# A change to a kernel

A Trainium2 kernel in Tile for eight cores. Each change is traced through the code before it is run; then its result is given, and at the end why.

## The inputs

From the reference program:

~~~python
D_MODEL = 2048
BATCH = 1
SEQ = 256
DEPTH = 1
CHUNK = 64
Q_BLOCK = 128
CONV_WIDTH = D_MODEL // 2
CONV_GROUPS = 8
CONV_K = 3
V_DIM = 128
N_HEADS = (D_MODEL - CONV_WIDTH) // V_DIM
QK_NOPE = 128
QK_ROPE = 64
Q_RANK = 768
KV_RANK = 512
ATTN_WIDTH = N_HEADS * V_DIM
MIX_WIDTH = CONV_WIDTH + ATTN_WIDTH
IN_WIDTH = 3 * CONV_WIDTH + Q_RANK + KV_RANK + QK_ROPE
D_FF = 4 * D_MODEL
ROPE_THETA = 10000.0
EPS = 1e-6
NEG_INF = -1e30
kernel_name = "hybrid_conv_mla_sandwich_block"
_drawn_inputs = setup_float32
def setup_float32(seed: int = 0) -> dict:
    key = jax.random.key(0)
    ks = jax.random.split(key, 17)
    def w(k, shape, fan_in):
        return jax.random.normal(k, shape, jnp.float32) * (fan_in ** -0.5)
    def gain(k, n):
        return 1.0 + 0.05 * jax.random.normal(k, (DEPTH, n), jnp.float32)
    return {
        "x": jax.random.normal(ks[0], (BATCH, SEQ, D_MODEL), jnp.float32),
        "pre_mix_g": gain(ks[1], D_MODEL),
        "w_in": w(ks[2], (DEPTH, D_MODEL, IN_WIDTH), D_MODEL),
        "conv_w": w(ks[3], (DEPTH, CONV_K, CONV_WIDTH), CONV_K),
        "q_norm_g": gain(ks[4], Q_RANK),
        "w_uq": w(ks[5], (DEPTH, Q_RANK, N_HEADS * (QK_NOPE + QK_ROPE)), Q_RANK),
        "kv_norm_g": gain(ks[6], KV_RANK),
        "w_ukv": w(ks[7], (DEPTH, KV_RANK, N_HEADS * (QK_NOPE + V_DIM)), KV_RANK),
        "conv_out_g": gain(ks[8], CONV_WIDTH),
        "attn_out_g": gain(ks[9], ATTN_WIDTH),
        "w_o": w(ks[10], (DEPTH, MIX_WIDTH, D_MODEL), MIX_WIDTH),
        "post_mix_g": gain(ks[11], D_MODEL),
        "pre_mlp_g": gain(ks[12], D_MODEL),
        "w_up": w(ks[13], (DEPTH, D_MODEL, D_FF), D_MODEL),
        "w_down": w(ks[14], (DEPTH, D_FF, D_MODEL), D_FF),
        "post_mlp_g": gain(ks[15], D_MODEL),
    }
def setup_float32(seed=0):
    import zlib
    import numpy as np
    out = dict(_drawn_inputs(seed))
    spreads = {}
    factors = {}
    for name, (base, spread) in spreads.items():
        noise = np.random.default_rng([zlib.crc32(name.encode()), seed]).standard_normal(out[name].shape)
        drawn = base * np.exp(spread * noise) if base else spread * noise
        out[name] = __import__('jax').numpy.asarray(drawn.astype(out[name].dtype))
    for name, factor in factors.items():
        out[name] = (out[name] * factor).astype(out[name].dtype)
    return out
def setup_inputs():
    return {k: jnp.asarray(v).astype(jnp.bfloat16) for k, v in setup_float32(0).items()}
~~~

## The kernel

This version passes the check below. Parts that the changes do not touch are left out, as marked.

~~~python
import contextlib
import math
import numpy as np
import ml_dtypes
import concourse.bass as bass
from concourse import mybir
BF = mybir.dt.bfloat16
F32 = mybir.dt.float32
ACTF = mybir.ActivationFunctionType
ALU = mybir.AluOpType
AX = mybir.AxisListType
ET = mybir.EngineType
ALL = ("core_a", "core_b", "hbm")
EPS = 1e-6
def input_shard_spec():
    return {
        "conv_w": (None, None, ALL),
        "w_uq": (None, None, ALL),
# ... lines 19 to 23 left out
        "w_up": (None, None, ALL),
        "w_down": (None, ALL, None),
    }
def _consts():
# ... lines 28 to 30 left out
    def put(g, name, arr):
        r, c = arr.shape
# ... lines 33 to 43 left out
    dup = np.zeros((84, 128), np.float32)
    swp = np.zeros((84, 128), np.float32)
    for j in range(64):
        for h in (0, 64):
            dup[20 + j, h + j] = 1
            swp[20 + (j + 32) % 64, h + j] = 1
    put(0, "dup", dup)
    put(0, "swp", swp)
    put(0, "cosd", np.concatenate([cos64, cos64], 0))
    put(0, "sind", np.concatenate([sin64, sin64], 0))
# ... lines 54 to 59 left out
    put(1, "sel2", (q[:, None] // 8 == q[None, :] // 8).astype(np.float32))
    put(1, "e8", (np.arange(8)[:, None] == q[None, :] % 8).astype(np.float32))
    put(1, "e16", (q[:, None] // 8 == np.arange(16)[None, :]).astype(np.float32))
    f = np.zeros((16, 256), np.float32)
    f[0:16:2, 0:128] = 1.0
    f[1:16:2, 128:256] = 1.0
    sc = np.zeros((8, 84, 2), np.float32)
    cbs = [np.concatenate(parts[g], 1).astype(ml_dtypes.bfloat16) for g in range(2)]
    mk = np.zeros((8, 84, 4), np.float32)
    for c in range(8):
        for j in range(2):
            for q in range(84):
                g = 168 * c + 84 * j + q
                mk[c, q, 2 * j + 0] = g < 768
                mk[c, q, 2 * j + 1] = 768 <= g < 1280
                sc[c, q, j] = 768 ** -0.5 if g < 768 else 512 ** -0.5
    return cbs, lay, f.astype(ml_dtypes.bfloat16), sc, mk.astype(ml_dtypes.bfloat16)
def kernel(tc, ins, outs):
    nc = tc.nc
    cb_np, lay, f_np, sc_np, mk_np = _consts()
    d_id = nc.inline_tensor(np.eye(128, dtype=np.float32).astype(ml_dtypes.bfloat16), name="c_ident")
    d_cb = [nc.inline_tensor(cb_np[g], name=f"c_bf{g}") for g in range(2)]
    d_sqk = nc.inline_tensor(f_np, name="c_sqk")
    d_sc = nc.inline_tensor(sc_np, name="c_sc")
    d_mk = nc.inline_tensor(mk_np, name="c_mk")
    out = outs[0]
    x = ins["x"]
    G8 = [list(range(8))]
    def sync_dep(a, b):
        tc.add_manual_dep(a.ins, b.ins.name, mybir.DependencyInfo(mybir.DependencyClass.Sync, mybir.DependencyReason.DATA), reason="pace")
    with contextlib.ExitStack() as stack:
        sb = stack.enter_context(tc.sbuf_pool(name="sb", bufs=1))
        pp = stack.enter_context(tc.psum_pool(name="ps", bufs=1))
        early = contextlib.ExitStack()
        cur = [early.enter_context(tc.sbuf_pool(name="early", bufs=1))]
        def M(name, shape, dt=BF):
            return sb.tile(shape, dt, name=name)
        def S(name, shape, dt=BF, tag=None):
# ... lines 98 to 112 stand in the diff
        nc.scalar.dma_start(out=grow1[:], in_=ins["pre_mix_g"][0, :].rearrange("(k p) -> k p", p=128))
        nc.scalar.dma_start(out=ident[:], in_=d_id[:, :])
        nc.scalar.preload_act_table_set("natural_log_exp_and_others")
        xs = [S(f"x{h}", [128, 2048]) for h in range(2)]
        for h in range(2):
            for q in range(2):
                nc.sync.dma_start(out=xs[h][:, q * 1024:(q + 1) * 1024], in_=x[0, h * 128:(h + 1) * 128, q * 1024:(q + 1) * 1024])
        pid = nc.sync.partition_id()
        pidv = nc.vector.partition_id()
        chain = []
        def ld(o, i, depth=4):
            d = nc.sync.dma_start(out=o, in_=i)
            if len(chain) >= depth:
                sync_dep(d, chain[-depth])
            chain.append(d)
            return d
        wc = S("wc", [128, 16, 256])
        for q in (3, 0, 1, 2):
            nc.sync.dma_start(out=wc[:, q * 4:(q + 1) * 4, :], in_=ins["w_in"][0, q * 512:(q + 1) * 512, bass.ds(pid * 168 + 2984, 256)].rearrange("(k p) f -> p k f", p=128))
        mk = S("mk", [84, 4])
        nc.sync.dma_start(out=mk[:], in_=d_mk[bass.ds(pid, 1), :, :].rearrange("o p f -> (o p) f"))
        sqs = S("sqs", [84, 2], F32)
        nc.sync.dma_start(out=sqs[:], in_=d_sc[bass.ds(pid, 1), :, :].rearrange("o p f -> (o p) f"))
        wq = S("wq", [84, 10, 256])
        wkv = S("wkv", [84, 7, 256])
# ... lines 138 to 155 stand in the diff
        ld(cb[1][:], d_cb[1][:, :])
        xo = M("xo", [128, 2, 256])
        for h in range(2):
            nc.sync.dma_start(out=xo[:, h, :], in_=x[0, bass.ds(pid * 16 + 128 * h, 16), :].rearrange("t (j f) -> (t j) f", j=8))
        gpr = M("gpr", [8, 256])
# ... lines 161 to 167 stand in the diff
        eps = M("eps", [128, 1], F32)
        nc.gpsimd.memset(eps[:], EPS)
        eps2 = M("eps2", [128, 1], F32)
        nc.gpsimd.memset(eps2[:], EPS * EPS)
        zero = M("zero", [128, 1], F32)
        nc.gpsimd.memset(zero[:], 0.0)
        lsc = M("lsc", [128, 1], F32)
        nc.gpsimd.memset(lsc[:], 0.5 * math.log(1.0 / 192.0))
        grow2 = S("grow2", [24, 128])
        nc.gpsimd.memset(grow2[:], 0.0)
        grq = S("grq", [1, 1344])
        nc.gpsimd.memset(grq[:, 1280:1344], 1.0)
        nc.gpsimd.dma_start(out=grq[:, 0:768], in_=ins["q_norm_g"][:, :])
        nc.gpsimd.dma_start(out=grq[:, 768:1280], in_=ins["kv_norm_g"][:, :])
        nc.gpsimd.dma_start(out=grow2[0:16, :], in_=ins["pre_mlp_g"][0, :].rearrange("(k p) -> k p", p=128))
        nc.gpsimd.dma_start(out=grow2[16:18, :], in_=ins["post_mix_g"][0, :].rearrange("(k p) -> k p", p=128))
        nc.gpsimd.dma_start(out=grow2[18:19, :], in_=ins["conv_out_g"][:, :])
        nc.gpsimd.dma_start(out=grow2[19:20, :], in_=ins["attn_out_g"][:, :])
# ... lines 186 to 193 stand in the diff
        nc.gpsimd.dma_start(out=wq[0:12, 9, 0:192], in_=ins["w_uq"][0, 756:768, :])
        nc.gpsimd.dma_start(out=wkv[12:84, 0, :], in_=ins["w_ukv"][0, 0:72, :])
        nc.gpsimd.dma_start(out=wkv[0:20, 6, :], in_=ins["w_ukv"][0, 492:512, :])
        mlr = M("mlr", [1, 384])
        nc.gpsimd.memset(mlr[:], 0.0)
        nc.gpsimd.memset(mlr[:, 0:64], 1.0)
        nc.gpsimd.memset(mlr[:, 320:384], -1e30)
        def C(name):
            g, a, b, r = lay[name]
            return cb[g][:r, a:b]
        cnt = [0]
        def rsqrt(o, i, scale, n=128, bias=None, p0=0):
            cnt[0] += 1
            t = S(f"lnt{cnt[0]}", [128, o.shape[-1]], F32, tag="lnt%d_%d" % (o.shape[-1], cnt[0] % 2))
            nc.scalar.activation(t[p0:p0 + n, :], i, ACTF.Ln, bias=eps[p0:p0 + n, :], scale=scale)
            if bias is None:
# ... lines 210 to 216 stand in the diff
            inc = cc.remote_dma_broadcast_einops(dst, src, remote_sem=s, **{kind: pat})
            cc.wait_inc(s, inc, acquire=[dst])
        def warm(b, n, w=128):
            pw = P(b, [128, 128])
            for _ in range(n):
                nc.tensor.matmul(pw[:, 0:w], ones[:], ones[:, 0:w], start=True, stop=True)
        warm(6, 32)
        gps = P(7, [128, 16], BF)
# ... lines 225 to 231 stand in the diff
        tb = [P(b, [128, 4, 256], BF) for b in range(4)]
# ... lines 233 to 490 stand in the diff
            ks = slice(k0, k1)
            n = (k1 - k0) // 2
            ygk = yg[h][:, :, 0:128].bitcast(BF).rearrange("p r (a f) -> p r a f", a=2)
            hv = hts[h][:, ks, :].rearrange("p (r a) f -> p r a f", a=2)
            nc.vector.tensor_tensor(hv, ygk[:, k0 // 2:k1 // 2, :, :], Rys[h][:].unsqueeze(1).unsqueeze(1).broadcast_to([128, n, 2, 128]), ALU.mult)
# ... lines 496 to 502 stand in the diff
                    nc.tensor.matmul(pb[h][m // 4][:, m % 4, :], wup[:, k, m * 128:(m + 1) * 128], hts[h][:, k, :], start=(k == 0 and m % 4 == 0), stop=(k == 15), skip_group_check=True)
        def act_fn(h):
            a = S(f"act{h}", [128, 8, 128])
            rl = S(f"rl{h}", [128, 8, 128])
            for g in range(2):
                gs = slice(4 * g, 4 * g + 4)
# ... lines 509 to 519 stand in the diff
        h2_mul(0, 0, 2)
        h2_mul(0, 2, 6)
        h2_add(0, 0, 2)
        h2_mul(0, 6, 10)
        h2_add(0, 2, 6)
        up_mm(0, 0, 4)
        h2_st(1)
        h2_mul(0, 10, 16)
        h2_add(0, 6, 10)
        h2_mul(1, 0, 2)
        h2_add(0, 10, 16)
        h2_mul(1, 2, 6)
        h2_add(1, 0, 2)
        h2_mul(1, 6, 10)
        h2_add(1, 2, 6)
        h2_mul(1, 10, 16)
        h2_add(1, 6, 10)
        h2_add(1, 10, 16)
        up_mm(0, 4, 8)
        for k in range(8, 16):
            up_mm(1, k - 8, k - 7)
            up_mm(0, k, k + 1)
        ryo = S("ryo", [128, 2], F32)
        for h in range(2):
            rj = S(f"rj{h}", [128, 16])
            nc.vector.scalar_tensor_tensor(rj[:], Rys[h][:, bass.ds(pidv * 16, 16)], 1.0, C("e16"), ALU.mult, ALU.mult, accum_out=ryo[:, h:h + 1])
        yv = yo[:].rearrange("p j (h a t) -> p j h a t", h=2, a=2)
        yp = S("yp", [128, 2, 2, 16, 8])
# ... lines 548 to 558 stand in the diff
        zj = S("zj", [128, 2, 256])
        zs = S("zs", [128, 2], F32)
        for h in range(2):
            nc.vector.scalar_tensor_tensor(z[:, h, :], pz[:, h, :, :].rearrange("p b f -> p (b f)"), ryo[:, h:h + 1], xo[:, h, :], ALU.mult, ALU.add)
            nc.scalar.activation(zj[:, h, :], z[:, h, :], ACTF.Square, accum_out=zs[:, h:h + 1])
# ... lines 564 to 570 stand in the diff
        rz2 = S("rz2", [128, 2], F32)
        nc.vector.reciprocal(rz2[:], rz1[:])
        lz2 = S("lz2", [128, 2], F32)
        nc.scalar.activation(lz2[:], rz2[:], ACTF.Ln)
        rz4 = S("rz4", [128, 2], F32)
        nc.vector.tensor_mul(rz4[:], rz2[:], rz2[:])
        nc.vector.tensor_scalar(rz4[:], rz4[:], 1.0 / 2048, None, ALU.mult)
        up_mm(1, 12, 16)
        acts[1] = act_fn(1)
# ... lines 580 to 586 stand in the diff
            if j % 2:
                nc.scalar.copy(ms[:], pd[:])
            else:
                nc.vector.tensor_copy(ms[:], pd[:])
            bc(mr_[h][j][:, c0:c1_], ms[:], "R (S t) f -> S (R t) f", kind="rearrange")
        pm = [P(4, [128, 256]), P(5, [128, 256])]
        def fsum(h, j8):
            o = selw0 + 7 - j8
            nc.tensor.matmul(pm[h][:], cb[1][:, o:o + 128], mr_[h][j8 // 2][:, (j8 % 2) * 256:(j8 % 2) * 256 + 256], start=(j8 == 0), stop=(j8 == 7))
        fin = {}
        def final_a(h):
            mj = S(f"mj{h}", [128, 256])
            mss = S(f"mss{h}", [128, 1], F32)
            nc.scalar.activation(mj[:], pm[h][:], ACTF.Square, accum_out=mss[:])
            pmg = S(f"pmg{h}", [128, 256], F32)
            nc.vector.tensor_mul(pmg[:], pm[h][:], gpost[:])
# ... lines 603 to 609 stand in the diff
            rf = S(f"rf{h}", [128, 1], F32)
            nc.scalar.activation(rf[:], lm[:], ACTF.Exp, scale=-0.5, bias=lz2[:, h:h + 1])
            oo = S(f"oo{h}", [128, 256])
            nc.vector.scalar_tensor_tensor(oo[:], pmg[:], rf[:], z[:, h, :], ALU.mult, ALU.add)
            bc(og[:, h, :, :], oo[:], "R p f -> S p R f")
            nc.sync.dma_start(
                out=out[0, h * 128:(h + 1) * 128, :].rearrange("(r t) (j f) -> (t j) r f", t=16, j=8),
                in_=og[:, h, :, :])
# ... lines 618 to 631 stand in the diff
            fsum(1, j8)
        final_a(1)
        final_b(1)
~~~

## The check

Each version is built for the chip and then run in the instruction-level simulator with its race detector on. The run must end, and the outputs must be finite and agree with the reference within bounds. A version can fail by a data race, a semaphore race, a deadlock, NaN or inf, wrong values, a read of memory that it has not written, or a refusal by the build. The simulator fills memory that was never written with NaN and refuses most reads of bytes that still belong to an earlier tile. Tile gives a tile its slot at its first write; tiles of one tag take their slots in the order in which the code first writes them, while other ready work may be reordered; a deadlock over slots is found when the kernel is built.

## Change 1, to the kernel above

~~~diff
--- before.py
+++ after.py
@@ -98,15 +98,15 @@
             return cur[0].tile(shape, dt, name=name, tag=tag or name)
         def P(b, shape, dt=F32):
             return pp.tile(shape, dt, name=f"bk{b}", tag=f"bk{b}")
-        cg = M("cg", [84, 8, 2, 256])
-        sg = M("sg", [16, 512])
-        cvg = M("cvg", [128, 8, 256])
+        cg = [M(f"cg{h}", [84, 8, 2, 128]) for h in range(2)]
+        sg = [M(f"sg{h}", [16, 256]) for h in range(2)]
+        cvg = [M(f"cvg{h}", [128, 8, 128]) for h in range(2)]
         atg = [M(f"atg{h}", [128, 8, 128]) for h in range(2)]
         yg = [M(f"yg{h}", [128, 8, 129], F32) for h in range(2)]
         yo = M("yo", [128, 8, 64])
         mr_ = [[M(f"mr{h}{j}", [128, 512]) for j in range(4)] for h in range(2)]
         og = M("og", [128, 2, 8, 256])
-        recvs = [cg, sg, cvg, *atg, *yg, yo, *mr_[0], *mr_[1], og]
+        recvs = [*cg, *sg, *cvg, *atg, *yg, yo, *mr_[0], *mr_[1], og]
         stack.enter_context(tc.manual_schedule(engines={ET.PE, ET.DVE, ET.Activation, ET.Pool, ET.SP}))
         ident = M("ident", [128, 128])
         grow1 = S("grow1", [16, 128])
@@ -138,18 +138,17 @@
         wv = S("wv", [128, 16, 3, 128])
         def ld_wv(j, q):
             return ld(wv[:, q * 4:(q + 1) * 4, j, :], ins["w_in"][0, q * 512:(q + 1) * 512, bass.ds(pid * 128 + 1024 * j, 128)].rearrange("(k p) f -> p k f", p=128))
-        for q in range(3):
-            ld_wv(2, q)
+        ld(wq[:, 0:9, 0:192], ins["w_uq"][0, 0:756, :].rearrange("(k p) f -> p k f", p=84))
         ld(wkv[:, 1:6, :], ins["w_ukv"][0, 72:492, :].rearrange("(k p) f -> p k f", p=84))
         cb = [M(f"cb{g}", [128, cb_np[g].shape[1]]) for g in range(2)]
         ld(cb[0][:], d_cb[0][:, :])
         sqk = M("sqk", [16, 256])
         nc.sync.dma_start(out=sqk[:], in_=d_sqk[:, :])
-        ld(wq[:, 0:9, 0:192], ins["w_uq"][0, 0:756, :].rearrange("(k p) f -> p k f", p=84))
-        gated = ld_wv(2, 3)
-        for j in (0, 1):
+        gated = ld_wv(2, 0)
+        for j in (2, 0, 1):
             for q in range(4):
-                ld_wv(j, q)
+                if (j, q) != (2, 0):
+                    ld_wv(j, q)
         wo = M("wo", [128, 16, 256])
         for q in range(4):
             ld(wo[:, q * 4:(q + 1) * 4, :], ins["w_o"][0, q * 512:(q + 1) * 512, :].rearrange("(k p) f -> p k f", p=128))
@@ -161,7 +160,7 @@
         nc.sync.dma_start(out=gpr[:], in_=ins["post_mlp_g"][0, :].rearrange("(j f) -> j f", j=8))
         wup = M("wup", [128, 16, 1024])
         for q in range(16):
-            ld(wup[:, q:(q + 1), :], ins["w_up"][0, q * 128:(q + 1) * 128, :].rearrange("(k p) f -> p k f", p=128))
+            ld(wup[:, q:(q + 1), :], ins["w_up"][0, q * 128:(q + 1) * 128, :].rearrange("(k p) f -> p k f", p=128), depth=2)
         wdn = M("wdn", [128, 8, 2048])
         ones = M("ones", [128, 128])
         nc.gpsimd.memset(ones[:], 1.0)
@@ -186,8 +185,6 @@
         nc.gpsimd.dma_start(out=grow2[20:23, :], in_=ins["conv_w"][0, :, :])
         identf = M("identf", [128, 128], F32)
         nc.gpsimd.tensor_copy(identf[:], ident[:])
-        idE = S("idE", [128, 128], F32)
-        nc.gpsimd.tensor_scalar(idE[:], ident[:], EPS / 2048, None, ALU.mult)
         nc.gpsimd.memset(wkv[:, 0, :], 0.0)
         nc.gpsimd.memset(wkv[:, 6, :], 0.0)
         nc.gpsimd.memset(wq[:, 9, :], 0.0)
@@ -210,7 +207,7 @@
                 nc.scalar.activation(o, t[p0:p0 + n, :], ACTF.Exp, scale=-0.5)
             else:
                 nc.scalar.activation(o, t[p0:p0 + n, :], ACTF.Exp, scale=-0.5, bias=bias)
-        cc = stack.enter_context(tc.collective(replica_groups=G8, shared_outs=[t[:] for t in recvs], sems=19))
+        cc = stack.enter_context(tc.collective(replica_groups=G8, shared_outs=[t[:] for t in recvs], sems=22))
         sems = list(cc.sems)
         def bc(dst, src, pat, kind="repeat"):
             s = sems.pop(0)
@@ -225,7 +222,7 @@
         nc.tensor.transpose(gps[:], grow1[:], ident[0:16, 0:16])
         gA = M("gA", [128, 16], F32)
         nc.vector.tensor_copy(gA[:], gps[:])
-        ssx = S("ssx", [128, 2], F32)
+        ssx = [S(f"ssx{h}", [128, 1], F32) for h in range(2)]
         hT = S("hT", [128, 16, 256])
         xg2 = M("xg2", [128, 16, 256])
         junk = [wdn[:, h, :] for h in range(2)]
@@ -233,258 +230,314 @@
         gq1 = S("gq1", [1, 168])
         gc = S("gc", [84, 2], F32)
         gB = M("gB", [128, 24], F32)
+        def hsl(h):
+            return slice(h * 128, (h + 1) * 128)
         def tr(h, b):
-            hs = slice(h * 128, (h + 1) * 128)
+            hs = hsl(h)
             for k in range(4):
                 kt = 4 * b + k
                 nc.tensor.transpose(tb[b][:, k, hs], xs[h][:, kt * 128:(kt + 1) * 128], ident[:])
-            if b == 3 or (b == 0 and h == 1):
+            if b == 2:
                 for k in range(4):
                     kt = 4 * b + k
                     nc.scalar.activation(hT[:, kt, hs], tb[b][:, k, hs], ACTF.Copy, scale=gA[:, kt:kt + 1])
             else:
                 nc.vector.tensor_tensor(hT[:, 4 * b:4 * b + 4, hs], tb[b][:, :, hs], gA[:, 4 * b:4 * b + 4].unsqueeze(2).broadcast_to([128, 4, 128]), ALU.mult)
         def sqx(h):
-            nc.scalar.activation(junk[h], xs[h][:], ACTF.Square, accum_out=ssx[:, h:h + 1])
-        for h in range(2):
-            for b in (3, 0, 1, 2):
-                tr(h, b)
+            nc.scalar.activation(junk[h], xs[h][:], ACTF.Square, accum_out=ssx[h][:])
+        pc = [P(4 + h, [84, 2, 128]) for h in range(2)]
+        def c_mm(h, q):
+            for k in range(4 * q, 4 * q + 4):
+                for j in range(2):
+                    nc.tensor.matmul(pc[h][:, j, :], wc[:, k, 88 + 84 * j:172 + 84 * j], hT[:, k, hsl(h)], start=(k == 12 and j == 0), stop=(k == 11), skip_group_check=True)
+        for b in (2, 3, 0, 1):
+            tr(0, b)
         sqx(0)
+        nc.vector.tensor_copy(gq1[:], grq[:, bass.ds(pidv * 168, 168)])
+        tr(1, 2)
+        tr(1, 3)
+        c_mm(0, 3)
+        tr(1, 0)
+        c_mm(0, 0)
+        tr(1, 1)
+        c_mm(1, 3)
+        c_mm(1, 0)
+        gps2 = P(7, [128, 2], F32)
+        for j in range(2):
+            nc.tensor.matmul(gps2[0:84, j:j + 1], gq1[0:1, 84 * j:84 * j + 84], ones[0:1, 0:1], start=True, stop=True)
+        nc.vector.tensor_copy(gc[:], gps2[0:84, 0:2])
+        gps3 = P(6, [128, 24], BF)
+        nc.tensor.transpose(gps3[:], grow2[:], ident[0:24, 0:24])
+        nc.vector.tensor_copy(gB[:], gps3[:])
+        Rp = [None, None]
+        R = [S(f"R{h}", [128, 128], F32) for h in range(2)]
+        def r_chain(h):
+            Rp[h] = P(6 if h == 0 else 3, [128, 128])
+            nc.tensor.matmul(Rp[h][:], ssx[h][:].broadcast_to([128, 128]), identf[:], start=True, stop=True)
+            rsqrt(R[h][:], Rp[h][:], 1.0 / 2048)
+            nc.vector.tensor_scalar(er[h][:], Rp[h][0:2, :], EPS / 16384, None, ALU.mult)
+        er = [S(f"er{h}", [2, 128], F32) for h in range(2)]
+        c_mm(0, 1)
+        r_chain(0)
+        c_mm(1, 1)
+        c_mm(0, 2)
+        c_mm(1, 2)
         def xg2_evac(b):
             nc.vector.tensor_tensor(xg2[:, 4 * b:4 * b + 4, :], tb[b][:], gB[:, 4 * b:4 * b + 4].unsqueeze(2).broadcast_to([128, 4, 256]), ALU.mult)
-        def gain_cols():
-            nc.vector.tensor_copy(gq1[:], grq[:, bass.ds(pidv * 168, 168)])
-            gps2 = P(7, [128, 32], F32)
+        cs = [S(f"cs{h}", [84, 2, 128]) for h in range(2)]
+        csq = [S(f"csq{h}", [84, 2, 128]) for h in range(2)]
+        ssl = [S(f"ssl{h}", [2, 2, 128]) for h in range(2)]
+        ssf = [S(f"ssf{h}", [2, 128], F32) for h in range(2)]
+        pss = [None, None]
+        for h in range(2):
             for j in range(2):
-                nc.tensor.matmul(gps2[0:84, j:j + 1], gq1[0:1, 84 * j:84 * j + 84], ones[0:1, 0:1], start=True, stop=True)
-            gps3 = P(6, [128, 24], BF)
-            nc.tensor.transpose(gps3[:], grow2[:], ident[0:24, 0:24])
-            nc.vector.tensor_copy(gc[:], gps2[0:84, 0:2])
-            nc.vector.tensor_copy(gB[:], gps3[:])
-        pc = [P(4 + j, [84, 256]) for j in range(2)]
-        for k in list(range(12, 16)) + list(range(0, 12)):
-            if k == 0:
-                gain_cols()
-                xg2_evac(3)
-                xg2_evac(0)
+                g = nc.scalar.activation(cs[h][:, j, :], pc[h][:, j, :], ACTF.Copy, scale=gc[:, j:j + 1])
+            if h == 0:
+                sync_dep(gated, g)
+            bc(cg[h][:].rearrange("p r j f -> p r (j f)"), cs[h][:].rearrange("p j f -> p (j f)"), "R p f -> S p R f")
+            if h == 0:
+                nc.gpsimd.tensor_copy(wq[:, :, 192:224], wq[:, :, 160:192])
+                nc.gpsimd.tensor_copy(wq[:, :, 224:256], wq[:, :, 128:160])
             for j in range(2):
-                nc.tensor.matmul(pc[j][:], wc[:, k, 88 + 84 * j:172 + 84 * j], hT[:, k, :], start=(k == 12), stop=(k == 11))
-        cs = S("cs", [84, 2, 256])
-        csq = S("csq", [84, 2, 256])
-        nc.vector.tensor_scalar(cs[:, 0, :], pc[0][:], gc[:, 0:1], None, ALU.mult)
-        sync_dep(gated, nc.scalar.activation(cs[:, 1, :], pc[1][:], ACTF.Copy, scale=gc[:, 1:2]))
-        bc(cg[:].rearrange("p r j f -> p r (j f)"), cs[:].rearrange("p j f -> p (j f)"), "R p f -> S p R f")
-        for j in range(2):
-            nc.scalar.activation(csq[:, j, :], pc[j][:], ACTF.Square, scale=sqs[:, j:j + 1])
+                nc.scalar.activation(csq[h][:, j, :], pc[h][:, j, :], ACTF.Square, scale=sqs[:, j:j + 1])
         sqx(1)
         for j in range(4):
             for q in range(4):
                 ld(wdn[:, q * 2:(q + 1) * 2, j * 512:(j + 1) * 512], ins["w_down"][0, q * 256:(q + 1) * 256, j * 512:(j + 1) * 512].rearrange("(k p) f -> p k f", p=128))
-        pu = {2: P(6, [128, 256])}
-        def conv_mm(j, k0, k1):
-            for k in range(k0, k1):
-                nc.tensor.matmul(pu[j][:], wv[:, k, j, :], hT[:, k, :], start=(k == 0), stop=(k == 15))
-        conv_mm(2, 0, 4)
-        pss = P(4, [2, 256])
+        def ss_send(h):
+            nc.vector.tensor_add(ssf[h][:], pss[h][:], er[h][:])
+            nc.vector.tensor_copy(ssl[h][:, 0, :], ssf[h][:])
+            nc.vector.tensor_sub(ssl[h][:, 1, :], ssf[h][:], ssl[h][:, 0, :])
+            bc(sg[h][:], ssl[h][:].rearrange("p a f -> p (a f)"), "R p f -> S (R p) f")
+        xg2_evac(3)
+        xg2_evac(0)
+        warm(7, 10)
+        pss[0] = P(7, [2, 128])
         for j in range(2):
-            nc.tensor.matmul(pss[:], mk[:, 2 * j:2 * j + 2], csq[:, j, :], start=(j == 0), stop=(j == 1))
-        ssl = S("ssl", [2, 2, 256])
-        nc.vector.tensor_copy(ssl[:, 0, :], pss[:])
-        nc.vector.tensor_sub(ssl[:, 1, :], pss[:], ssl[:, 0, :])
-        bc(sg[:], ssl[:].rearrange("p a f -> p (a f)"), "R p f -> S (R p) f")
-        conv_mm(2, 4, 12)
-        for b in (1, 2):
-            xg2_evac(b)
-        Rp = P(5, [128, 256])
-        for h in range(2):
-            nc.tensor.matmul(Rp[:, h * 128:(h + 1) * 128], ssx[:, h:h + 1].broadcast_to([128, 128]), identf[:], start=True, stop=True)
-        R = S("R", [128, 256], F32)
-        rsqrt(R[:], Rp[:], 1.0 / 2048)
-        prq = P(7, [128, 2, 256])
-        for i in range(2):
-            for h in range(2):
-                nc.tensor.matmul(prq[:, i, h * 128:(h + 1) * 128], ssx[:, h:h + 1].broadcast_to([128, 128]), idE[:], start=(i == 0 and h == 0), stop=False, skip_group_check=True)
-        ev = S("ev", [128, 2], F32)
-        nc.vector.tensor_scalar(ev[:], ssx[:], EPS / 2048, EPS * EPS, ALU.mult, ALU.add)
-        gg2 = M("gg2", [128, 2], F32)
-        nc.vector.tensor_copy(gg2[:], gB[:, bass.ds(pidv * 2, 2)])
-        nc.vector.tensor_mul(gg2[:], gg2[:], gB[:, 16:18])
-        nc.gpsimd.tensor_copy(wq[:, :, 192:224], wq[:, :, 160:192])
-        nc.gpsimd.tensor_copy(wq[:, :, 224:256], wq[:, :, 128:160])
-        cosR = S("cosR", [128, 256], F32)
-        sinR = S("sinR", [128, 256], F32)
-        nc.gpsimd.tensor_mul(cosR[:], R[:], C("cosd"))
-        nc.gpsimd.tensor_mul(sinR[:], R[:], C("sind"))
+            nc.tensor.matmul(pss[0][:], mk[:, 2 * j:2 * j + 2], csq[0][:, j, :], start=(j == 0), stop=(j == 1))
+        ss_send(0)
+        xg2_evac(1)
+        xg2_evac(2)
+        warm(0, 20)
+        cosR = [S(f"cosR{h}", [128, 128], F32) for h in range(2)]
+        sinR = [S(f"sinR{h}", [128, 128], F32) for h in range(2)]
+        def rope_tab(h):
+            nc.gpsimd.tensor_mul(cosR[h][:], R[h][:], C("cosd")[:, hsl(h)])
+            nc.gpsimd.tensor_mul(sinR[h][:], R[h][:], C("sind")[:, hsl(h)])
+        rope_tab(0)
         csT = S("csT", [128, 256])
         nc.gpsimd.tensor_copy(csT[0:64, :], C("cosd")[0:64, :])
         nc.gpsimd.tensor_copy(csT[64:128, :], C("sind")[64:128, :])
         R2 = S("R2", [128, 256], F32)
-        nc.gpsimd.tensor_mul(R2[:], R[:], R[:])
-        cgt = cg[:].rearrange("p r j f -> p (r j) f")
-        pkr = P(3, [128, 2, 256])
-        nc.tensor.matmul(pkr[:, 0, :], C("dup"), cgt[:, 15, :], start=True, stop=True)
-        nc.tensor.matmul(pkr[:, 1, :], C("swp"), cgt[:, 15, :], start=True, stop=True)
-        pk = P(4, [128, 256])
-        for t in range(7):
-            nc.tensor.matmul(pk[:], wkv[:, t, 0:128], cgt[:, 9 + t, :], start=(t == 0), stop=(t == 6))
-        pq = [P(1, [128, 256]), P(5, [128, 256])]
-        def q_mm(m):
+        gg2 = M("gg2", [128, 2], F32)
+        def W(name, shape, dt=BF):
+            return [S(f"{name}{h}", shape, dt) for h in range(2)]
+        X1, X2, X3 = [None] * 2, [None] * 2, [None] * 2
+        lnq = [S(f"lnq{h}", [128, 256], F32, tag=f"x{h}") for h in range(2)]
+        Rkq, rv, lnv = W("Rkq", [128, 2, 128], F32), W("rv", [128, 1], F32), W("lnv", [128, 1], F32)
+        kr1, kr2, qrc = W("kr1", [128, 128], F32), W("kr2", [128, 128], F32), W("qrc", [128, 128], F32)
+        krT, kT, qT, qrT, vt = W("krT", [128, 128]), W("kT", [128, 128]), W("qT", [128, 128]), W("qrT", [128, 128]), W("vt", [128, 128])
+        cgt = [cg[h][:].rearrange("p r j f -> p (r j) f") for h in range(2)]
+        def kv_mm(h):
+            X1[h] = P(4 if h == 0 else 2, [128, 4, 128])
+            c = cgt[h]
+            nc.tensor.matmul(X1[h][:, 0, :], C("dup"), c[:, 15, :], start=True, stop=True)
+            nc.tensor.matmul(X1[h][:, 1, :], C("swp"), c[:, 15, :], start=True, stop=True)
+            for t in range(7):
+                nc.tensor.matmul(X1[h][:, 2, :], wkv[:, t, 0:128], c[:, 9 + t, :], start=(t == 0), stop=(t == 6))
+            for t in range(7):
+                nc.tensor.matmul(X1[h][:, 3, :], c[:, 9 + t, :], wkv[:, t, 128:256], start=(t == 0), stop=(t == 6))
+        def q_mm(h, m):
+            if m == 1:
+                X3[h] = P(5 if h == 0 else 3, [128, 2, 128])
             for t in range(10):
-                nc.tensor.matmul(pq[m][:], wq[:, t, m * 128:(m + 1) * 128], cgt[:, t, :], start=(t == 0), stop=(t == 9))
-        for i in range(2):
+                nc.tensor.matmul(X3[h][:, m, :], wq[:, t, m * 128:(m + 1) * 128], cgt[h][:, t, :], start=(t == 0), stop=(t == 9))
+        def ss_mm(h):
+            X2[h] = P(1, [128, 257])
+            for i in range(2):
+                for a in range(2):
+                    nc.tensor.matmul(X2[h][:, i * 128:(i + 1) * 128], sqk[:, i * 128:(i + 1) * 128], sg[h][:, a * 128:(a + 1) * 128], start=(a == 0), stop=(a == 1))
             for a in range(2):
-                nc.tensor.matmul(prq[:, i, :], sqk[:, i * 128:(i + 1) * 128], sg[:, a * 256:(a + 1) * 256], start=False, stop=(a == 1), skip_group_check=True)
-        q_mm(1)
-        q_mm(0)
-        pvr = P(0, [128, 2])
-        for tt in range(2):
-            for a in range(2):
-                nc.tensor.matmul(pvr[:, tt:tt + 1], sg[:, a * 256 + tt * 128:a * 256 + (tt + 1) * 128], sqk[:, 128:129], start=(a == 0), stop=(a == 1))
-        pv = P(2, [128, 2, 128])
-        for tt in range(2):
-            for t in range(7):
-                nc.tensor.matmul(pv[:, tt, :], cgt[:, 9 + t, tt * 128:(tt + 1) * 128], wkv[:, t, 128:256], start=(t == 0), stop=(t == 6))
-        lnq = S("lnq", [128, 2, 256], F32)
-        nc.scalar.activation(lnq[:], prq[:], ACTF.Ln, bias=eps2[:])
-        Rkv = S("Rkv", [128, 256], F32)
-        nc.scalar.activation(Rkv[:], lnq[:, 1, :], ACTF.Exp, scale=-0.5)
-        Rq = S("Rq", [128, 256], F32)
-        nc.scalar.activation(Rq[:], lnq[:, 0, :], ACTF.Exp, scale=-0.5, bias=lsc[:])
-        kr1 = S("kr1", [128, 256], F32)
-        kr2 = S("kr2", [128, 256], F32)
-        krT = S("krT", [128, 256])
-        nc.vector.tensor_mul(kr1[:], pkr[:, 0, :], cosR[:])
-        nc.vector.tensor_mul(kr2[:], pkr[:, 1, :], sinR[:])
-        nc.vector.tensor_add(krT[:], kr1[:], kr2[:])
-        qrc = S("qrc", [128, 256], F32)
-        nc.vector.tensor_mul(qrc[:], pq[1][:], csT[:])
-        lnv = S("lnv", [128, 2], F32)
-        nc.vector.tensor_add(lnv[:], pvr[:], ev[:])
-        rv = S("rv", [128, 2], F32)
-        nc.scalar.activation(lnv[:], lnv[:], ACTF.Ln)
-        nc.scalar.activation(rv[:], lnv[:], ACTF.Exp, scale=-0.5)
-        kT = S("kT", [128, 256])
-        nc.vector.tensor_mul(kT[:], pk[:], Rkv[:])
-        qrT = S("qrT", [128, 256])
-        nc.vector.tensor_mul(qrT[:], qrc[:], Rq[:])
-        qT = S("qT", [128, 256])
-        nc.vector.tensor_mul(qT[:], pq[0][:], Rq[:])
-        vt = S("vt", [128, 2, 128])
-        for tt in range(2):
-            nc.scalar.activation(vt[:, tt, :], pv[:, tt, :], ACTF.Copy, scale=rv[:, tt:tt + 1])
-        psc, pe, rs, ri, pn, ppt, pT, po, osq, ats = ([None, None] for _ in range(10))
-        conv_mm(2, 12, 16)
-        for a in range(2):
+                nc.tensor.matmul(X2[h][:, 256:257], sg[h][:, a * 128:(a + 1) * 128], sqk[:, 128:129], start=(a == 0), stop=(a == 1))
+            nc.scalar.activation(lnq[h][:], X2[h][:, 0:256], ACTF.Ln, bias=eps2[:])
+            nc.scalar.activation(Rkq[h][:, 1, :], lnq[h][:, 128:256], ACTF.Exp, scale=-0.5)
+            nc.scalar.activation(Rkq[h][:, 0, :], lnq[h][:, 0:128], ACTF.Exp, scale=-0.5, bias=lsc[:])
+            nc.scalar.activation(lnv[h][:], X2[h][:, 256:257], ACTF.Ln, bias=eps2[:])
+            nc.scalar.activation(rv[h][:], lnv[h][:], ACTF.Exp, scale=-0.5)
+            nc.scalar.activation(vt[h][:], X1[h][:, 3, :], ACTF.Copy, scale=rv[h][:])
+        def kr_evac(h):
+            nc.vector.tensor_mul(kr1[h][:], X1[h][:, 0, :], cosR[h][:])
+            nc.vector.tensor_mul(kr2[h][:], X1[h][:, 1, :], sinR[h][:])
+            nc.vector.tensor_add(krT[h][:], kr1[h][:], kr2[h][:])
+        def q_evac(h):
+            nc.vector.tensor_mul(qrc[h][:], X3[h][:, 1, :], csT[:, hsl(h)])
+            nc.vector.tensor_mul(kT[h][:], X1[h][:, 2, :], Rkq[h][:, 1, :])
+            nc.vector.tensor_mul(qrT[h][:], qrc[h][:], Rkq[h][:, 0, :])
+            nc.vector.tensor_mul(qT[h][:], X3[h][:, 0, :], Rkq[h][:, 0, :])
+        psc, pe, rs, ri, pn, ppt, pT, po, osq, ats, ro = ([None, None] for _ in range(11))
+        def score(a):
             nk = 128 * (a + 1)
-            qs = slice(a * 128, (a + 1) * 128)
-            psc[a] = P(3 if a == 0 else 7, [128, nk])
-            nc.tensor.matmul(psc[a][:], mlr[:, 0:128], mlr[:, 384 - nk:384], start=True, stop=False)
-            nc.tensor.matmul(psc[a][:], qrT[:, qs], krT[:, 0:nk], start=False, stop=False)
-            nc.tensor.matmul(psc[a][:], qT[:, qs], kT[:, 0:nk], start=False, stop=True)
+            psc[a] = P(5 if a == 0 else 3, [128, nk])
+            for kb in range(a + 1):
+                o = psc[a][:, kb * 128:(kb + 1) * 128]
+                nc.tensor.matmul(o, qrT[a][:], krT[kb][:], start=True, stop=False)
+                nc.tensor.matmul(o, qT[a][:], kT[kb][:], start=False, stop=(kb != a))
+                if kb == a:
+                    nc.tensor.matmul(o, mlr[:, 0:128], mlr[:, 256:384], start=False, stop=True)
             nmx = S(f"nmx{a}", [128, 1], F32)
             nc.vector.reduce_max(nmx[:], psc[a][:], AX.X, negate=True)
             pe[a] = S(f"pe{a}", [128, nk])
             rs[a] = S(f"rs{a}", [128, 1], F32)
             nc.scalar.activation(pe[a][:], psc[a][:], ACTF.Exp, bias=nmx[:], accum_out=rs[a][:])
-        pu[0] = P(1, [128, 256])
-        conv_mm(0, 0, 8)
-        for a in range(2):
-            nk = 128 * (a + 1)
             ri[a] = S(f"ri{a}", [128, 1], F32)
             nc.vector.reciprocal(ri[a][:], rs[a][:])
             pn[a] = S(f"pn{a}", [128, nk])
             nc.vector.tensor_scalar(pn[a][:], pe[a][:], ri[a][:], None, ALU.mult)
-            ppt[a] = P(4 if a == 0 else 0, [128, nk], BF)
+        def ptrans(a):
+            nk = 128 * (a + 1)
+            ppt[a] = P(4 if a == 0 else 2, [128, nk], BF)
             for kt in range(a + 1):
                 nc.tensor.transpose(ppt[a][:, kt * 128:(kt + 1) * 128], pn[a][:, kt * 128:(kt + 1) * 128], ident[:])
-            if a == 0:
-                conv_mm(0, 8, 11)
-        ce = S("ce", [128, 256], F32, tag="kr1")
-        for a in range(2):
-            nk = 128 * (a + 1)
-            if a == 1:
-                nc.vector.tensor_mul(ce[:], pu[2][:], R2[:])
             pT[a] = S(f"pT{a}", [128, nk])
             nc.vector.tensor_copy(pT[a][:], ppt[a][:])
-        conv_mm(0, 11, 14)
-        for a in range(2):
+        def pvmm(a):
             po[a] = P(5 if a == 0 else 3, [128, 128])
             for kt in range(a + 1):
-                nc.tensor.matmul(po[a][:], vt[:, kt, :], pT[a][:, kt * 128:(kt + 1) * 128], start=(kt == 0), stop=(kt == a))
+                nc.tensor.matmul(po[a][:], vt[kt][:], pT[a][:, kt * 128:(kt + 1) * 128], start=(kt == 0), stop=(kt == a))
             osq[a] = S(f"osq{a}", [128, 128])
             nc.scalar.activation(osq[a][:], po[a][:], ACTF.Square)
-        conv_mm(0, 14, 16)
-        pu[1] = P(2, [128, 256])
-        conv_mm(1, 0, 4)
-        cu = S("cu", [128, 258], F32)
-        nc.gpsimd.memset(cu[:, 0:2], 0.0)
-        nc.vector.tensor_mul(cu[:, 2:258], pu[0][:], ce[:])
-        c1 = S("c1", [128, 256], F32, tag="qrc")
-        ro = [None, None]
-        for a in range(2):
-            pos_ = P(7 if a == 0 else 4, [128, 128])
+        def onorm(a):
+            pos_ = P(4 if a == 0 else 2, [128, 128])
             nc.tensor.matmul(pos_[:], ones[:], osq[a][:], start=True, stop=True)
             ro[a] = S(f"ro{a}", [128, 128], F32)
             rsqrt(ro[a][:], pos_[:], 1.0 / 128)
-            if a == 0:
-                nc.scalar.activation(c1[:], cu[:, 2:258], ACTF.Copy, scale=gB[:, 22:23])
-        conv_mm(1, 4, 16)
-        be = S("be", [128, 256], F32, tag="kr2")
         def send_at(a):
             ats[a] = S(f"ats{a}", [128, 128])
             nc.vector.scalar_tensor_tensor(ats[a][:], po[a][:], gB[:, 19:20], ro[a][:], ALU.mult, ALU.mult)
             bc(atg[a][:], ats[a][:], "R p f -> S p R f")
+        pu = {}
+        def conv_mm(j, q, half=None):
+            fs = slice(0, 256) if half is None else hsl(half)
+            for k in range(4 * q, 4 * q + 4):
+                nc.tensor.matmul(pu[j, half][:], wv[:, k, j, :], hT[:, k, fs], start=(k == 0), stop=(k == 15))
+        pu[2, None] = P(6, [128, 256])
+        kv_mm(0)
+        q_mm(0, 1)
+        ss_mm(0)
+        q_mm(0, 0)
+        kr_evac(0)
+        q_evac(0)
+        pss[1] = P(7, [2, 128])
+        for j in range(2):
+            nc.tensor.matmul(pss[1][:], mk[:, 2 * j:2 * j + 2], csq[1][:, j, :], start=(j == 0), stop=(j == 1))
+        r_chain(1)
+        ss_send(1)
+        rope_tab(1)
+        for h in range(2):
+            nc.gpsimd.tensor_mul(R2[:, hsl(h)], R[h][:], R[h][:])
+        nc.vector.tensor_copy(gg2[:], gB[:, bass.ds(pidv * 2, 2)])
+        nc.vector.tensor_mul(gg2[:], gg2[:], gB[:, 16:18])
+        conv_mm(2, 0)
+        conv_mm(2, 1)
+        score(0)
+        kv_mm(1)
+        conv_mm(2, 2)
+        ptrans(0)
+        q_mm(1, 1)
+        ss_mm(1)
+        pvmm(0)
+        q_mm(1, 0)
+        kr_evac(1)
+        q_evac(1)
+        onorm(0)
+        conv_mm(2, 3)
         send_at(0)
+        ce = S("ce", [128, 256], F32)
+        nc.vector.tensor_mul(ce[:], pu[2, None][:], R2[:])
+        pu[0, None] = P(7, [128, 256])
+        conv_mm(0, 0)
+        conv_mm(0, 1)
+        score(1)
+        conv_mm(0, 2)
+        conv_mm(0, 3)
+        ptrans(1)
+        cu = S("cu", [128, 258], F32)
+        nc.gpsimd.memset(cu[:, 0:2], 0.0)
+        nc.vector.tensor_mul(cu[:, 2:258], pu[0, None][:], ce[:])
+        pu[1, 0] = P(0, [128, 128])
+        conv_mm(1, 0, 0)
+        conv_mm(1, 1, 0)
+        pvmm(1)
+        c1 = S("c1", [128, 256], F32, tag="ce")
+        nc.scalar.activation(c1[:], cu[:, 2:258], ACTF.Copy, scale=gB[:, 22:23])
+        conv_mm(1, 2, 0)
+        onorm(1)
         nc.vector.scalar_tensor_tensor(c1[:], cu[:, 1:257], gB[:, 21:22], c1[:], ALU.mult, ALU.add)
+        nc.vector.scalar_tensor_tensor(c1[:], cu[:, 0:256], gB[:, 20:21], c1[:], ALU.mult, ALU.add)
+        for h in range(2):
+            nc.vector.tensor_mul(c1[:, hsl(h)], c1[:, hsl(h)], R[h][:])
+        conv_mm(1, 3, 0)
+        yc = [S(f"yc{h}", [128, 128], F32) for h in range(2)]
+        ycs = [S(f"ycs{h}", [128, 128]) for h in range(2)]
+        rc = [S(f"rc{h}", [128, 128], F32) for h in range(2)]
+        cvs = [S(f"cvs{h}", [128, 128]) for h in range(2)]
+        def cnorm(h):
+            pcs = P(6, [128, 128])
+            nc.tensor.matmul(pcs[:], ones[:], ycs[h][:], start=True, stop=True)
+            rsqrt(rc[h][:], pcs[:], 1.0 / 128)
+            nc.vector.scalar_tensor_tensor(cvs[h][:], yc[h][:], gB[:, 18:19], rc[h][:], ALU.mult, ALU.mult)
+            bc(cvg[h][:], cvs[h][:], "R p f -> S p R f")
+        def ymul(h):
+            nc.vector.tensor_mul(yc[h][:], pu[1, h][:], c1[:, hsl(h)])
+            nc.scalar.activation(ycs[h][:], yc[h][:], ACTF.Square)
+        ymul(0)
+        pu[1, 1] = P(1, [128, 128])
+        conv_mm(1, 0, 1)
+        cnorm(0)
+        conv_mm(1, 1, 1)
+        conv_mm(1, 2, 1)
+        conv_mm(1, 3, 1)
         send_at(1)
-        nc.vector.scalar_tensor_tensor(c1[:], cu[:, 0:256], gB[:, 20:21], c1[:], ALU.mult, ALU.add)
-        nc.vector.tensor_mul(be[:], c1[:], R[:])
-        nc.vector.tensor_mul(be[:], pu[1][:], be[:])
-        ycs = S("ycs", [128, 256])
-        nc.scalar.activation(ycs[:], be[:], ACTF.Square)
-        warm(3, 12)
-        pcs = P(0, [128, 256])
-        nc.tensor.matmul(pcs[:], ones[:], ycs[:], start=True, stop=True)
-        rc = S("rc", [128, 256], F32, tag="cosR")
-        rsqrt(rc[:], pcs[:], 1.0 / 128)
-        cvs = S("cvs", [128, 256])
-        nc.vector.scalar_tensor_tensor(cvs[:], be[:], gB[:, 18:19], rc[:], ALU.mult, ALU.mult)
-        bc(cvg[:], cvs[:], "R p f -> S p R f")
-        early.close()
-        cur[0] = stack.enter_context(tc.sbuf_pool(name="late", bufs=1, reuse_waits="tile"))
-        sel2 = M("sel2", [128, 128], F32)
-        nc.gpsimd.tensor_copy(sel2[:], C("sel2"))
-        py = [P(1 + h, [128, 2, 128]) for h in range(2)]
+        ymul(1)
+        py = [P(7, [128, 2, 128]), None]
         def wo_mm(h, k0, k1):
             for k in range(k0, k1):
-                rhs = cvg[:, k, h * 128:(h + 1) * 128] if k < 8 else atg[h][:, k - 8, :]
+                rhs = cvg[h][:, k, :] if k < 8 else atg[h][:, k - 8, :]
                 for ft in range(2):
                     nc.tensor.matmul(py[h][:, ft, :], wo[:, k, ft * 128:(ft + 1) * 128], rhs, start=(k == 8 and ft == 0), stop=(k == 7), skip_group_check=True)
-        for h in range(2):
-            wo_mm(h, 8, 16)
-        warm(3, 16)
-        wo_mm(0, 0, 8)
         ys = [S(f"ys{h}", [128, 129], F32) for h in range(2)]
-        for h in range(2):
+        ysq = [S(f"ysq{h}", [128, 2, 128]) for h in range(2)]
+        def y_evac(h):
             ysb = ys[h][:, 0:128].bitcast(BF)
-            ysq = S(f"ysq{h}", [128, 2, 128])
-            nc.scalar.activation(ysq[:], py[h][:], ACTF.Square)
+            nc.scalar.activation(ysq[h][:], py[h][:], ACTF.Square)
             for ft in range(2):
                 nc.vector.tensor_scalar(ysb[:, ft * 128:ft * 128 + 128], py[h][:, ft, :], gg2[:, ft:ft + 1], None, ALU.mult)
-            if h == 0:
-                wo_mm(1, 0, 5)
-            pys = P(3 if h == 0 else 0, [128, 1])
+        def y_send(h):
+            pys = P(6, [128, 1])
             for ft in range(2):
-                nc.tensor.matmul(pys[:], ysq[:, ft, :], ones[:, 0:1], start=(ft == 0), stop=(ft == 1))
+                nc.tensor.matmul(pys[:], ysq[h][:, ft, :], ones[:, 0:1], start=(ft == 0), stop=(ft == 1))
             nc.vector.tensor_copy(ys[h][:, 128:129], pys[:])
             bc(yg[h][:], ys[h][:], "R p f -> S p R f")
-            if h == 0:
-                wo_mm(1, 5, 8)
-        yos = S("yos", [128, 8, 2, 2, 16])
+        wo_mm(0, 8, 16)
+        cnorm(1)
+        wo_mm(0, 0, 8)
+        y_evac(0)
+        py[1] = P(1, [128, 2, 128])
+        wo_mm(1, 8, 12)
+        y_send(0)
+        wo_mm(1, 12, 16)
+        wo_mm(1, 0, 8)
+        y_evac(1)
+        y_send(1)
+        yos = S("yos", [128, 8, 2, 2, 16], tag="wc")
         for h in range(2):
             for ft in range(2):
                 nc.scalar.activation(yos[:, :, h, ft, :], py[h][:, ft, :].rearrange("p (s t) -> p s t", s=8), ACTF.Copy, scale=gB[:, 16 + ft:17 + ft])
         bc(yo[:], yos[:].rearrange("p s h a t -> p s (h a t)"), "R p S f -> S p R f", kind="rearrange")
+        sel2 = M("sel2", [128, 128], F32)
+        nc.gpsimd.tensor_copy(sel2[:], C("sel2"))
+        early.close()
+        cur[0] = stack.enter_context(tc.sbuf_pool(name="late", bufs=1, reuse_waits="tile"))
         hts = [S(f"h2_{h}", [128, 16, 128]) for h in range(2)]
         Rys = [S(f"Ry{h}", [128, 128]) for h in range(2)]
         def h2_mul(h, k0, k1):
@@ -496,7 +549,7 @@
         def h2_add(h, k0, k1):
             ks = slice(k0, k1)
             nc.vector.tensor_tensor(hts[h][:, ks, :], hts[h][:, ks, :], xg2[:, ks, h * 128:(h + 1) * 128], ALU.add)
-        pb = [[P(4 + 2 * h + g, [128, 4, 128]) for g in range(2)] for h in range(2)]
+        pb = [[P(4 - 2 * h + g, [128, 4, 128]) for g in range(2)] for h in range(2)]
         def up_mm(h, k0, k1):
             for k in range(k0, k1):
                 for m in range(8):
@@ -509,11 +562,10 @@
                 nc.scalar.activation(rl[:, gs, :], pb[h][g][:], ACTF.Relu)
                 nc.vector.tensor_mul(a[:, gs, :], rl[:, gs, :], rl[:, gs, :])
             return a
-        warm(3, 30)
         def h2_st(h):
             st = S(f"st{h}", [128, 1], F32)
             nc.vector.reduce_sum(st[:], yg[h][:, :, 128:129].rearrange("p r o -> p (r o)"), AX.X)
-            pry = P(0 if h == 0 else 3, [128, 128])
+            pry = P(6, [128, 128])
             nc.tensor.matmul(pry[:], st[:].broadcast_to([128, 128]), identf[:], start=True, stop=True)
             rsqrt(Rys[h][:], pry[:], 1.0 / 2048)
         h2_st(0)
@@ -548,11 +600,11 @@
         for h in range(2):
             for b in range(2):
                 nc.gpsimd.tensor_copy(yp[:, h, b, :, :], yv[:, :, h, b, :].rearrange("p j t -> p t j"))
-        pz = P(3, [128, 2, 2, 128])
+        pz = P(0, [128, 2, 2, 128])
         for h in range(2):
             for b in range(2):
                 nc.tensor.matmul(pz[:, h, b, :], yp[:, h, b, :, :].rearrange("p t j -> p (t j)"), ident[:], start=True, stop=True)
-        pgp = P(2, [128, 256])
+        pgp = P(6, [128, 256])
         nc.tensor.matmul(pgp[:], C("e8"), gpr[:], start=True, stop=True)
         acts = [act_fn(0), None]
         z = S("z", [128, 2, 256], F32)
@@ -564,7 +616,7 @@
         gpost = S("gpost", [128, 256])
         nc.scalar.copy(gpost[:], pgp[:])
         up_mm(1, 8, 12)
-        pzs = P(3, [128, 2])
+        pzs = P(0, [128, 2])
         nc.tensor.matmul(pzs[:], sel2[:], zs[:], start=True, stop=True)
         rz1 = S("rz1", [128, 2], F32)
         nc.vector.tensor_scalar(rz1[:], pzs[:], 1.0 / 2048, EPS, ALU.mult, ALU.add)
@@ -580,7 +632,7 @@
         selw0 = lay["selw"][1]
         def down(h, j, cols=(0, 512), bank=None):
             c0, c1_ = cols
-            pd = P(j % 4 if bank is None else bank, [128, c1_ - c0])
+            pd = P((1, 6, 7, 0)[j % 4 if bank is None else bank], [128, c1_ - c0])
             for m in range(8):
                 nc.tensor.matmul(pd[:], acts[h][:, m, :], wdn[:, m, j * 512 + c0:j * 512 + c1_], start=(m == 0), stop=(m == 7))
             ms = S(f"ms{h}{j}{c0}", [128, c1_ - c0])
@@ -603,7 +655,7 @@
             fin[h] = (mss, pmg)
         def final_b(h):
             mss, pmg = fin[h]
-            pms = P(6 + h, [128, 1])
+            pms = P(2 + h, [128, 1])
             nc.tensor.matmul(pms[:], sel2[:], mss[:], start=True, stop=True)
             lm = S(f"lm{h}", [128, 1], F32)
             nc.scalar.activation(lm[:], pms[:], ACTF.Ln, bias=eps[:], scale=rz4[:, h:h + 1])
@@ -618,14 +670,12 @@
         for j in range(4):
             down(0, j)
         down(1, 0)
-        for j8 in range(6):
-            fsum(0, j8)
-        down(1, 1)
-        for j8 in range(6, 8):
+        for j8 in range(8):
             fsum(0, j8)
         final_a(0)
+        down(1, 1)
+        final_b(0)
         down(1, 2)
-        final_b(0)
         down(1, 3, (0, 256), bank=3)
         down(1, 3, (256, 512), bank=0)
         for j8 in range(8):
~~~

### Trace

1. Hunks in diff order.
 - `cg`, `sg`, `cvg` become per-half receive tiles; `recvs` follows.
 - The SP queue is reordered: `wq` earlier, `gated` is now `ld_wv(2, 0)`; `wup` uses `depth=2`.
 - `idE` is removed; `sems=19` becomes 22; `ssx` is split.
 - The front, attention and conv are rewritten per half: all eight banks, tags `x{h}`, `ce`, `wc`, and new tiles `er`, `ssf`, `yc`.
 - `ys`, `ysq`, `yos` move to the early pool, and `early.close()` moves below `bc(yo...)`.
 - The tail remaps banks: `pb` 4/5 and 2/3, `pry` and `pgp` 6, `pz` and `pzs` 0, `down` (1,6,7,0), `pms` 2+h. `fsum(0)` precedes `down(1, 1)`.

2. Do 22 semaphores match the `sems.pop(0)` calls? Calls: `cg` 2, `sg` 2, `atg` 2, `cvg` 2, `yg` 2, `yo` 1. `down(0, j)` gives 4, `down(1, 0..2)` gives 3, and the two half-width calls give 2. `final_a` or `final_b` gives `og` 2. The sum is 22. The old sum is 1+1+2+1+2+1+9+2 = 19, so the count agrees.

3. Can `gated` deadlock SP? `sync_dep(gated, g)` makes the first wv load wait for the activation of `cs[0]`, j=1. That needs `c_mm(0, 3/0/1/2)`, hence `wc`, `xs`, `ident`, `gA`, and `gc` from `grq` and `ones`. SP loads among these precede `gated`; the others are on the Activation and Pool queues. Ahead of `g` on Activation stand the hT copies, `sqx(0)` and R[0]'s rsqrt. None needs wv, `wo`, `cb[1]` or `wup`. `cb[0]`, `sqk`, `sqs` and `wq[:, 0:9]` are issued before `gated`. There is no cycle.
 The twelve wv loads: (2,0) once, then j=2 with q=1..3, j=0 with q=0..3, j=1 with q=0..3. All are present.

4. Accumulation in `pc[h]`, one bank holding j=0 and j=1. First trip `c_mm(0, 3)`: k=12, j=0 starts and clears the bank's bits over the written quadrants; j=1 finds them clear and overwrites. Later trips add, and k=11 ends. The orders 3,0,1,2 hold for both halves. The Trainium skill's PSUM page names exactly this idiom, one `first_mm` per bank with disjoint columns, as sound. hT k=12..15 comes from `tr(h, 3)`, placed before `c_mm(h, 3)`; blocks 0, 1 and 2 likewise.

5. Other shared banks. `kv_mm` fills four 128-column regions of a 2048-byte tile, each group finished before the next start. A start clears bits and not data, so finished regions survive. `q_mm(h, 1)` precedes `q_mm(h, 0)`, each complete. `ss_mm` has three sequential groups in 257 columns. `score(1)`: kb=0 stops at the qT product, kb=1 then starts and stops at the mask. All these groups are sequential.

6. Does any bank get a new tile while the old one is still read later in the program?
 - Bank 0: tb[0] (last `xg2_evac(0)`), warm, pu[1,0] (`ymul(0)`), pz, pzs, pd.
 - Bank 1: tb[1], X2[0], X2[1], pu[1,1] (`ymul(1)`), py[1] (yos), pd. `py[1] = P(1...)` is written after `ymul(1)`.
 - Bank 2: tb[2], X1[1], ppt[1], pos_, pb[1][0], pms.
 - Bank 3: tb[3], Rp[1], X3[1], psc[1], po[1] (`send_at(1)`), pb[1][1], pms.
 - Bank 4: pc[0], X1[0], ppt[0], pos_, pb[0][0], pm[0].
 - Bank 5: pc[1], X3[0], psc[0], po[0] (`send_at(0)`), pb[0][1], pm[1].
 - Bank 6: warm, gps3, Rp[0], pu[2], both pcs, both pys, both pry, pgp, pd.
 - Bank 7: gps, gps2, warm, pss[0], pss[1], pu[0], py[0], pd.
 In each list the last read precedes the next first write, so the release can always be met. Two engines reading one bank, as DVE and Activation do on Rp, are serialised by the tile dependencies.

7. SBUF tags. `lnq` takes `x{h}`: xs[1]'s last reader is `sqx(1)`, earlier than `ss_mm(0)`. `c1` takes `ce`, last read by the `cu` product. `yos` (1024 B) takes `wc` (8192 B), last read by `c_mm(1, 2)`. `junk` rows of `wdn` are written by `sqx(1)` before the `wdn` loads in program order. None traps a live tile.

8. Is there space? Bytes per partition.
 Early: x 8192, wc 8192, wv 12288, hT 8192, wq 5120, wkv 3584, grq 2688, grow1/grow2/gq1/scalars about 900: 49156. R, er, cs, csq, ssl, ssf, cosR, sinR at 1024 each: 8192. csT 512, R2 1024, Rkq 2048, kr1/kr2/qrc 3072, five bf16 pairs 2560: 9216. pe/pn/pT 2304, osq 512, ro 1024, ats 512, ce 1024, cu 1032: 6408. yc 1024, ycs 512, rc 1024, cvs 512, ys 1032, ysq 1024, lnt 1024: 6152. Early is about 79124.
 Persistent: receives 43072, wup and wdn 65536, xg2 and wo 16384, xo 1024, gpr, sqk, identf, sel2 2048, ident and ones 512, mlr 768, cb about 2400 with one put left out, scalars about 180: 131924.
 The total is about 211050 against about 208 KiB. It fits with about 1,700 B spare, a margin the tag sharing creates. Padding of small tiles takes a few hundred bytes. The late pool is far smaller than early.

9. Values without `idE`. `er[h] = Rp*EPS/16384`; eight cores sum it to EPS·ssx/2048, and `eps2` supplies EPS², matching the old terms, including `lnv` with `bias=eps2[:]`. `er` is assigned before `r_chain(0)` is called, and `ssf` adds one PSUM and one SBUF input.
 Mask: `mlr[:, 256:384]` is 0 for 64 columns and then -1e30, on the diagonal block only; this equals the old 256-wide row, whose first 192 entries are 0.
 Conv: c1 gets three taps, then R per half, then pu[1,h]; this equals the old `be`. The taps at columns 0 and 1 read the Pool memset of `cu[:, 0:2]`.

10. First reads of moved names. `cosR[0]` is written by Pool before `kr_evac(0)`, and `csT` before `q_evac(0)`. `gg2` is written before `y_evac(0)`, `R[1]` by `r_chain(1)` before `rope_tab(1)` and R2, and wq columns 192:256 before `q_mm(0, 1)`. `cvg[h]` and `atg[h]` are each sent before the matching `wo_mm`. Pool operands are all SBUF.

11. Do the moved sends outlive early? `yos` and `ys` are sources inside early, closed after their `bc`; the late pool is opened with `reuse_waits="tile"`. The body of `bc` is partly left out, so its issuing engine is unseen; the printed call takes the source AP, and the sends are tracked accesses ahead of the close.

12. Tail. `down(1,3,...)` uses indices 3 and 0, so banks 0 and 1. `fsum(0)` needs only the h=0 messages, which every core sends before `down(1, 1)`, so no cross-core cycle forms. pm[0] is complete before `final_a(0)`, and `final_b(0)` uses bank 2 after `acts[1]` read it.

13. Weighing: no fault was followed to an end. The riskiest new access is the SBUF total, closed by step 8's sum with `tag=f"x{h}"`; next is py[1] in bank 1, closed by `ymul(1)` standing before its first write. The forecast is that the version passes, with residual doubt over space and the unseen lines.

Verdict before the run: it passes the check (chance of passing: 80 in 100).

### Result

The version passed the check.

## Why change 1 passed

A near version read memory that it had not written, or went out of bounds:

~~~text
concourse.bass_interp.WorkerFailure: Worker process crashed during simulation: 4 (exit code 1), 5 (exit code 1), 7 (exit code 1), 8 (exit code 1)
Worker 4 raised RuntimeError: Attempt to read data for sbuf tensor R1_374 (id: 62) accessed memory that's uninitialized
(The other workers' errors are in this exception's `raised`, and on stderr.)
~~~

From that version to this one:

~~~diff
--- before.py
+++ after.py
@@ -322,14 +322,12 @@
         cosR = [S(f"cosR{h}", [128, 128], F32) for h in range(2)]
         sinR = [S(f"sinR{h}", [128, 128], F32) for h in range(2)]
-        for h in range(2):
+        def rope_tab(h):
             nc.gpsimd.tensor_mul(cosR[h][:], R[h][:], C("cosd")[:, hsl(h)])
             nc.gpsimd.tensor_mul(sinR[h][:], R[h][:], C("sind")[:, hsl(h)])
-            if h == 0:
-                csT = S("csT", [128, 256])
-                nc.gpsimd.tensor_copy(csT[0:64, :], C("cosd")[0:64, :])
-                nc.gpsimd.tensor_copy(csT[64:128, :], C("sind")[64:128, :])
+        rope_tab(0)
+        csT = S("csT", [128, 256])
+        nc.gpsimd.tensor_copy(csT[0:64, :], C("cosd")[0:64, :])
+        nc.gpsimd.tensor_copy(csT[64:128, :], C("sind")[64:128, :])
         R2 = S("R2", [128, 256], F32)
-        for h in range(2):
-            nc.gpsimd.tensor_mul(R2[:, hsl(h)], R[h][:], R[h][:])
         gg2 = M("gg2", [128, 2], F32)
         def W(name, shape, dt=BF):
@@ -435,4 +433,7 @@
         r_chain(1)
         ss_send(1)
+        rope_tab(1)
+        for h in range(2):
+            nc.gpsimd.tensor_mul(R2[:, hsl(h)], R[h][:], R[h][:])
         nc.vector.tensor_copy(gg2[:], gB[:, bass.ds(pidv * 2, 2)])
         nc.vector.tensor_mul(gg2[:], gg2[:], gB[:, 16:18])
~~~

The easiest place to break was the first read of `R[1]`. `R[h]` is written only inside `r_chain(h)`, by `rsqrt(R[h][:], Rp[h][:], 1.0 / 2048)`. `r_chain(0)` stands among the `c_mm` calls, but `r_chain(1)` stands much later, after `q_evac(0)` and the `pss[1]` products.

In the near version `for h in range(2):` multiplied `R[h][:]` by the cos and sin tables, and squared it into `R2`, at a point where only `r_chain(0)` had been written. The h=1 trip therefore read a tile that no earlier instruction had written. Tile builds dependencies from the accesses in the order in which the code writes them, so the later write of `R1` could not hold that read back. The message names the same tile: `sbuf tensor R1_374` "accessed memory that's uninitialized".

In this version `rope_tab(0)` alone stays early. `rope_tab(1)` and the `R2` loop follow `r_chain(1)` and `ss_send(1)`. Their readers come later still: `kr_evac(1)` for `cosR[1]` and `sinR[1]`, and `nc.vector.tensor_mul(ce[:], pu[2, None][:], R2[:])` for both halves of `R2`. The deciding rule comes from the code's order and the message: a tile's writer must precede its reader in the code.

On a chip. No chip run of this version is shown, and a pass in the simulator leaves that open.

The trace in hindsight. The forecast was right. Step 10 decided it: "`R[1]` by `r_chain(1)` before `rope_tab(1)` and R2" is exactly what the near version lacked. Step 13 ranked space and `py[1]` as the riskiest instead, although the order around `R[1]` was the fragile place.

Step 3's twelve wv loads recount as 1 + 3 + 4 + 4 = 12, and the SP loads among the inputs of `g` do precede `gated`. Step 2's 22 recounts: 11 sends up to `yo`, 9 from `down`, 2 for `og`.

The pass settles the space doubt of step 8 and bears out the slot order of step 6. Step 8 rested partly on left-out lines, among them one of the `put` calls behind the size of `cb`. Step 11 is false in "The body of `bc` is partly left out": `s = sems.pop(0)` stands in the diff, and the `inc = cc.remote_dma_broadcast_einops(...)` and `cc.wait_inc(...)` lines printed in the kernel are the rest of it; those lines simply name no issuing engine.

To carry over. When a per-half split moves one half's producer later, check for each half separately that every loop over both halves, side-engine table work included, stands after that half's writer in the code.
